# A change to a kernel

A Trainium2 kernel in raw Bass. Each change is traced through the code before it is run; then its result is given, and at the end why.

## The inputs

From the reference program:

~~~python
D_MODEL = 1024
BATCH = 1
SEQ = 1024
DEPTH = 1
D_MIX = D_MODEL
D_ATTN = D_MIX // 2
D_POOL = D_MIX - D_ATTN
N_DIFF_HEADS = 4
DIFF_QK_DIM = D_ATTN // (2 * N_DIFF_HEADS)
DIFF_V_DIM = 2 * DIFF_QK_DIM
POOL_WINDOWS = (2, 4, 8, 16)
N_POOL_GROUPS = len(POOL_WINDOWS)
POOL_GROUP_DIM = D_POOL // N_POOL_GROUPS
D_IN_PROJ = 3 * D_ATTN + D_POOL
N_EXPERTS = 32
TOP_K = 4
D_FF = D_MODEL
SWIGLU_LIMIT = 7.0
SWIGLU_ALPHA = 1.702
Q_BLOCK = 128
MOE_BLOCK = 128
RMS_EPS = 1e-5
kernel_name = "hymba_style_diffattn_pool_moe_block"
_drawn_inputs = setup_inputs
def setup_inputs(seed: int = 0) -> dict:
    key = jax.random.key(seed)
    ks = jax.random.split(key, 24)
    f32 = jnp.float32
    L = DEPTH
    def nrm(k, shape, scale):
        return jax.random.normal(k, shape, f32) * scale
    return {
        "x": nrm(ks[0], (BATCH, SEQ, D_MODEL), 1.0),
        "norm1_g": 1.0 + nrm(ks[1], (L, D_MODEL), 0.02),
        "w_in": nrm(ks[2], (L, D_MODEL, D_IN_PROJ), D_MODEL ** -0.5),
        "lambda_q1": nrm(ks[3], (L, DIFF_QK_DIM), 0.1),
        "lambda_k1": nrm(ks[4], (L, DIFF_QK_DIM), 0.1),
        "lambda_q2": nrm(ks[5], (L, DIFF_QK_DIM), 0.1),
        "lambda_k2": nrm(ks[6], (L, DIFF_QK_DIM), 0.1),
        "subln_g": 1.0 + nrm(ks[7], (L, DIFF_V_DIM), 0.02),
        "w_pool": nrm(ks[8], (L, N_POOL_GROUPS, POOL_GROUP_DIM, POOL_GROUP_DIM), POOL_GROUP_DIM ** -0.5),
        "b_pool": nrm(ks[9], (L, N_POOL_GROUPS, POOL_GROUP_DIM), 0.01),
        "pool_scale": 1.0 + nrm(ks[10], (L, D_POOL), 0.02),
        "w_out": nrm(ks[11], (L, D_MIX, D_MODEL), D_MIX ** -0.5),
        "norm2_g": 1.0 + nrm(ks[12], (L, D_MODEL), 0.02),
        "router_w": nrm(ks[13], (L, D_MODEL, N_EXPERTS), D_MODEL ** -0.5),
        "router_b": nrm(ks[14], (L, N_EXPERTS), 0.01),
        "w_gate": nrm(ks[15], (L, N_EXPERTS, D_MODEL, D_FF), D_MODEL ** -0.5),
        "b_gate": nrm(ks[16], (L, N_EXPERTS, D_FF), 0.01),
        "w_up": nrm(ks[17], (L, N_EXPERTS, D_MODEL, D_FF), D_MODEL ** -0.5),
        "b_up": nrm(ks[18], (L, N_EXPERTS, D_FF), 0.01),
        "w_down": nrm(ks[19], (L, N_EXPERTS, D_FF, D_MODEL), D_FF ** -0.5),
        "b_down": nrm(ks[20], (L, N_EXPERTS, D_MODEL), 0.01),
        "final_g": 1.0 + nrm(ks[21], (D_MODEL,), 0.02),
    }
def setup_inputs(seed=0):
    import zlib
    import numpy as np
    out = dict(_drawn_inputs(seed))
    spreads = {}
    factors = {'lambda_q2': 34.365,
     'b_gate': 8.0,
     'b_up': 22.425,
     'b_down': 8.0,
     'final_g': 7.554,
     'b_pool': 2.893}
    for name, (base, spread) in spreads.items():
        noise = np.random.default_rng([zlib.crc32(name.encode()), seed]).standard_normal(out[name].shape)
        drawn = base * np.exp(spread * noise) if base else spread * noise
        out[name] = __import__('jax').numpy.asarray(drawn.astype(out[name].dtype))
    for name, factor in factors.items():
        out[name] = (out[name] * factor).astype(out[name].dtype)
    return out
~~~

## The kernel

This version passes the check below. Parts that the changes do not touch are left out, as marked.

~~~python
import math
import numpy as np
import concourse.bass as bass
import concourse.mybir as mybir
from concourse.alu_op_type import AluOpType as ALU
from contextlib import ExitStack
ACT = mybir.ActivationFunctionType
AX = mybir.AxisListType.X
F32, BF16, I32, U32 = mybir.dt.float32, mybir.dt.bfloat16, mybir.dt.int32, mybir.dt.uint32
P = 128
S, D = 1024, 1024
TB, KC = S // P, D // P
D_ATTN, HEADS, DQK, DV = 512, 4, 64, 128
# ... lines 14 to 19 left out
HALF = 512
# ... lines 21 to 31 left out
class Order:
    def __init__(self, eng, sem, base=0):
        self.eng, self.sem, self.n, self.base = eng, sem, 0, base
    def did(self, ins):
        self.n += 1
        ins.then_inc(self.sem, 1)
    def need(self):
        if isinstance(self.base, int) and not self.base + self.n:
            return
        self.eng.wait_ge(self.sem, self.base + self.n)
# ... lines 42 to 45 left out
def rsqrt_mean(eng, order, out, sums, tmp, n):
# ... lines 47 to 51 left out
    for step in range(3):
# ... lines 53 to 59 left out
        order.did(eng.tensor_tensor(y if step < 2 else out, y, t, ALU.mult))
def rsqrt_mean_dve(dve, order, out, sums, tmp, n):
# ... lines 62 to 67 left out
    for step in range(3):
# ... lines 69 to 76 left out
        order.did(dve.scalar_tensor_tensor(y if step < 2 else out, t, 1.5, y, ALU.add, ALU.mult))
def layer(nc, d, rows, out):
    with ExitStack() as ctx:
        sb = lambda name, shape, dt=F32: ctx.enter_context(nc.sbuf_tensor(name, shape, dt))
        sem = lambda name: ctx.enter_context(nc.semaphore(name))
        ps = ctx.enter_context(nc.psum_tensor("ps", [P, 8, HALF], F32))
        x = sb("x", [P, TB, D])
        xn = sb("xn", [P, TB, D])
        hT = sb("hT", [P, KC, S])
        qk = sb("qk", [P, 2, KC, HALF])
        v = sb("v", [P, TB, D_ATTN])
        u_all = sb("u_all", [P, KC, HALF])
        ring = sb("w_ring", [P, 2, KC, HALF])
        qkT = qk[:, :, :, :].rearrange("p a (h c) n -> p a h (c n)", h=HEADS)
        uT = u_all[:, :, :].rearrange("p (g c) n -> p g (c n)", g=POOLS)
        w = [qk[:, 0], qk[:, 1], v[:, :, :], u_all[:, :, :], ring[:, 0], ring[:, 1]]
# ... lines 93 to 95 left out
        early = sb("early", [P, POOLS * P + 4 * DQK])
        wp = early[:, 0:POOLS * P].rearrange("p (g n) -> p g n", n=P)
        lam_in = early[:, POOLS * P:].rearrange("p (i n) -> p i n", n=DQK)
        bias = early[:, :].rearrange("p (i m e) -> p i m e", i=3, e=E)
        rw = sb("rw", [P, KC, E])
# ... lines 101 to 107 left out
        o_rms = sb("o_rms", [P, 5, HEADS])
        soft = sb("soft", [P, 8, 2])
        r0 = sb("r0", [P, 2, HEADS])
        junk = uT[:, 3]
        pool_a, pool_b = (v[:, 2 * i:2 * i + 2, :].rearrange("p a n -> p (a n)") for i in (2, 3))
        last_a, last_b = (ring[:, 1, 2 * i:2 * i + 2].rearrange("p a n -> p (a n)") for i in range(2))
        comb = xn[:, 6:8]
        combT = [xn[:, i].rearrange("p (k t) -> p k t", t=P) for i in (1, 2)]
        probs_a = [xn[:, 3, 0:HALF], xn[:, 3, HALF:D], xn[:, 6, HALF:D], xn[:, 7, HALF:D]]
        probs_b = [hT[:, 4 + i] for i in range(4)]
        ot = xn[:, 0, HALF:D]
        o4 = ot.rearrange("p (h t) -> p h t", h=HEADS)
        o_sq = xn[:, 0, 0:HALF].rearrange("p (h t) -> p h t", h=HEADS)
        mix_a, mixT = xn[:, 4:6].rearrange("p a (h n) -> p (a h) n", n=HALF), hT
# ... lines 122 to 124 left out
        h2 = [hT[:, 6], hT[:, 7], xn[:, 2], xn[:, 3]]
# ... lines 126 to 131 left out
        r.bias = bias
# ... lines 133 to 144 left out
        flat = hT[:, :, :].rearrange("p k n -> p (k n)")
        taken = [0]
        def of_hT(*shape, dt=F32):
# ... lines 148 to 151 left out
            assert taken[0] <= KC * S
# ... lines 153 to 158 left out
        xT, aT = of_hT(KC, SLOTS), of_hT(KC, SLOTS)
# ... lines 160 to 164 left out
        m_slot, m_iota, m_bias, m_at = of_hT(TB), of_hT(SLOTS), of_hT(3, KC), of_hT(1)
# ... lines 166 to 168 left out
        yT = x[:, 2:4].rearrange("p a n -> p (a n)")[:, 0:KC * SLOTS].rearrange("p (k n) -> p k n", n=SLOTS)
        t_rows, b_rows = x[:, 2], x[:, 5:7]
        past = x[:, 4, 0:MORE * E].rearrange("p (i e) -> p i e", e=E)
        pair = [ps[:, 2 * i:2 * i + 2, :].rearrange("p a (b n) -> p (a b) n", n=HALF // 2) for i in range(PAIRS)]
# ... lines 173 to 176 left out
        x2 = qk[:, :, :, :].rearrange("p a (b c) n -> p (a b) (c n)", c=2)
        junk_f, x_last = x[:, 7], xg
        small_f = x[:, 4, MORE * E:MORE * E + 10]
        ss_l, rstd_l, tmp_l = small_f[:, 0:2], small_f[:, 2:4], small_f[:, 4:10].rearrange("p (i h) -> p i h", h=2)
        x_in = [sem(f"x_in{b}") for b in range(TB)]
        vec_in, lam_ld, g2_in, wp_in, rw_in, rb_in = (sem(n) for n in ("vec_in", "lam_ld", "g2_in", "wp_in", "rw_in", "rb_in"))
        w_in = [sem(f"w_in{i}") for i in range(6)]
        biases_in = sem("biases_in")
        zeroed, zero_st = sem("zeroed"), [sem(f"zero_st{i}") for i in range(4)]
        consts, squares, normed, vec_ready = sem("consts"), sem("squares"), sem("normed"), sem("vec_ready")
# ... lines 187 to 192 stand in the diff
        out_mm, x1_ready, h2_ready, sq2 = (sem(n) for n in ("out_mm", "x1_ready", "h2_ready", "sq2"))
        row_mm, row_ev = sem("row_mm"), {"act": sem("row_act"), "dve": sem("row_dve")}
        logit_mm, topped, exp_top, scale_ready, hit_ready, gates_done = (sem(n) for n in (
            "logit_mm", "topped", "exp_top", "scale_ready", "hit_ready", "gates_done"))
        member_ready, rank_mm, sums, tables, cleared = (sem(n) for n in ("member_ready", "rank_mm", "sums", "tables", "cleared"))
        widths_ready, lists_ready = sem("widths_ready"), sem("lists_ready")
        order_r, gate_o = sem("order_r"), sem("gate_o")
        bias_mm, first_in, gate_mm, gate_read, bias_ready = (sem(n) for n in ("bias_mm", "first_in", "gate_mm", "gate_read", "bias_ready"))
        x1_st, h2_st = [sem(f"x1_st{b}") for b in range(TB)], [sem(f"h2_st{b}") for b in range(TB)]
        w_ready = [sem(f"w_ready{g}") for g in range(GROUPS)]
        onehot_ready, idx_mm, idx_ready = sem("onehot_ready"), sem("idx_mm"), sem("idx_ready")
        gathered, scattered, b_in = sem("gathered"), sem("scattered"), [sem(f"b_in{i}") for i in range(2)]
        turn_mm, back_mm = [sem(f"turn_mm{h}") for h in range(2)], [sem(f"back_mm{h}") for h in range(2)]
        xT_ready, a_ready = sem("xT_ready"), sem("a_ready")
        group_done, pair_free = sem("group_done"), sem("pair_free")
        gate_s, up_s, g_ready, sg_ready = sem("gate_s"), sem("up_s"), sem("g_ready"), sem("sg_ready")
        y_ready, order_e, passed = sem("y_ready"), sem("order_e"), sem("passed")
        m_go, m_w, m_hot, m_idx, m_tab, m_in = (sem(n) for n in ("m_go", "m_w", "m_hot", "m_idx", "m_tab", "m_in"))
        m_turn, m_x, m_mm, m_left, m_sg, m_a = (sem(n) for n in ("m_turn", "m_x", "m_mm", "m_left", "m_sg", "m_a"))
        m_back, m_y, m_out, m_order = (sem(n) for n in ("m_back", "m_y", "m_out", "m_order"))
        all_added, order_f, gf_in = sem("all_added"), sem("order_f"), sem("gf_in")
        squares_f, ready_f, ready_a, rstd_f, times_g = (sem(n) for n in ("squares_f", "ready_f", "ready_a", "rstd_f", "times_g"))
        last_in, last_z, last_sq, last_f, last_out = (sem(n) for n in ("last_in", "last_z", "last_sq", "last_f", "last_out"))
        jobs = [("norm", q, k, "act" if k % 2 else "dve") for q in range(2) for k in range(KC)]
        jobs += [(t, h, q, "act" if q else "dve") for t in ("q", "k") for h in range(4) for q in range(2)]
        first_late = len(jobs)
        rows_v = [("v", b, 0, "act") for b in range(TB)]
        rows_u = [("u", h, q, "act" if q else "dve") for h in range(4) for q in range(2)]
        rows_p = [[("pool", g, q, "dve") for q in range(2)] for g in range(POOLS)]
        slots_a = [[rows_v[1]]] + [[j] for j in rows_u[0:5]] + [[rows_v[2]] + rows_p[0], [rows_u[5]], [rows_u[6]] + rows_p[1], [rows_u[7]],
                   [rows_v[3]], [rows_v[4]], [rows_v[5]], [rows_v[6]], rows_p[2] + rows_p[3], [rows_v[7]]]
# ... lines 224 to 231 stand in the diff
        def emptied(n):
            who = jobs[n][3]
            return who, sum(j[3] == who for j in jobs[:n + 1])
        units = [(i, h) for i in range(TB) for h in range(HEADS)]
        turns = [sum(-(-(i + 1) // 4) for i, h in units[:u]) for u in range(len(units) + 1)]
        def width_of(eng, e):
            return eng.value_load(r.width[0:1, bass.ds(e + 1, 1)], min_val=0, max_val=len(WIDTHS) - 1)
        def past_first(eng, wide, body):
# ... lines 240 to 243 left out
        def others(eng, body, first=None, then=None, end=None):
# ... lines 245 to 247 left out
            with eng.If(n > 0):
                if end:
                    end()
                if first:
                    first()
# ... lines 253 to 265 left out
        with nc.Block() as block:
            @block.sync
            def _(sp):
# ... lines 269 to 275 left out
                for t, c in enumerate((0, 1, 2, 3)):
                    if t >= 2:
                        sp.wait_ge(job_done, 16 + 8 * (t - 1))
                    sp.dma_start(ring[:, t % 2], d["w_in"][0, :, c * HALF:(c + 1) * HALF].rearrange(
                        "(k p) n -> p k n", p=P)).then_inc(w_in[t], 16)
                for n in range(2):
                    if n:
                        sp.wait_ge(pooled, POOLS)
                    else:
                        sp.wait_ge(job_done, number[rows_v[TB - 1]] + 1)
                    sp.dma_start(ring[:, n], d["w_out"][0, :, n * HALF:(n + 1) * HALF].rearrange(
                        "(k p) n -> p k n", p=P)).then_inc(w_in[4 + n], 16)
                def weights(e, g):
                    src, c = sources[g]
                    return src[0, e, :, c * HALF:(c + 1) * HALF].rearrange("(k p) n -> p k n", p=P)
                sp.wait_ge(scored, 2 * len(units))
# ... lines 292 to 295 left out
                for b in range(TB):
                    if b == TB - 1:
                        sp.wait_ge(out_mm, 2 * TB)
                        for i, bias in enumerate((d["b_gate"], d["b_up"], d["b_down"])):
                            sp.dma_start(bias_rows[:, i, :], bias[0]).then_inc(biases_in, 16)
# ... lines 301 to 312 left out
                for e in range(E):
                    for g, (src, c) in enumerate(sources):
# ... lines 315 to 322 left out
                        sp.dma_start(w[g][:, :, :], src[0, e, :, c * HALF:(c + 1) * HALF].rearrange(
                            "(k p) n -> p k n", p=P)).then_inc(w_ready[g], 16)
                def body(i):
                    e = more_expert(sp, i)
                    sp.wait_ge(m_go, i + 1)
                    for g, (src, c) in enumerate(sources):
                        sp.dma_start(w[g][:, :, :], src[0, bass.ds(e, 1), :, c * HALF:(c + 1) * HALF].rearrange(
# ... lines 330 to 356 left out
            def _(pool):
# ... lines 358 to 370 left out
                pool.memset(hT[:, 0, :], 0.0).then_inc(zeroed, 1)
# ... lines 372 to 377 left out
                for i, dst in enumerate((rows.x1, rows.h2)):
                    for h in range(PAD // P):
                        z = 2 * i + h
                        pool.dma_start(dst[S + h * P:S + (h + 1) * P, :], hT[:, 0, :]).then_inc(zero_st[z], 16)
# ... lines 382 to 435 left out
                def rows_in(tab_e, h):
                    n = HALVES[h]
                    return pool.indirect_dma_start(out=xg[0:n, h, :], out_offset=None, in_=rows.h2[:, :],
                                                   in_offset=bass.IndirectOffsetOnAxis(ap=tab_e[0:n, h:h + 1].bitcast(U32), axis=0))
                def rows_add(tab_e, h):
                    n = HALVES[h]
                    return pool.indirect_dma_start(out=rows.x1[:, :], out_offset=bass.IndirectOffsetOnAxis(
                        ap=tab_e[0:n, h:h + 1].bitcast(U32), axis=0), in_=y[0:n, h, :], in_offset=None, compute_op=ALU.add)
# ... lines 444 to 488 left out
                def rows_of_last(nh):
                    for h in range(nh):
                        n = HALVES[h]
                        pool.indirect_dma_start(out=x_last[0:n, h, :], out_offset=None, in_=rows.x1[:, :],
                                                in_offset=bass.IndirectOffsetOnAxis(ap=last_tab[0:n, h:h + 1].bitcast(U32), axis=0)
                                                ).then_inc(last_in, 32 // nh)
                past_first(pool, wide[E - 1], rows_of_last)
                def last_rows_out(nh):
                    for h in range(nh):
# ... lines 498 to 500 left out
                        pool.indirect_dma_start(out=out[0], out_offset=bass.IndirectOffsetOnAxis(
                            ap=last_tab[0:n, h:h + 1].bitcast(U32), axis=0), in_=x_last[0:n, h, :], in_offset=None,
# ... lines 503 to 514 left out
                def last_rows_back():
                    for h, n in enumerate(HALVES):
                        pool.indirect_dma_start(out=rows.x1[:, :], out_offset=bass.IndirectOffsetOnAxis(
                            ap=last_tab[0:n, h:h + 1].bitcast(U32), axis=0), in_=y[0:n, h, :], in_offset=None).then_inc(last_out, 16)
# ... lines 519 to 531 left out
                others(pool, body, end=end, first=last_rows_back, then=lambda: pool.sem_inc(all_added, 1))
            @block.scalar
            def _(act):
# ... lines 535 to 548 left out
                act.activation(lam[:, 2:4], lam[:, 0:2], ACT.Exp).then_inc(lam_exp, 1)
                def empty(n):
                    what, a, b, who = jobs[n]
                    if who != "act":
                        return
                    act.wait_ge(job_done, n + 1)
                    bank = ps[:, bank_of(n), :]
                    if what == "norm":
                        if n == 1:
                            act.wait_ge(vec_ready, 1)
# ... lines 559 to 565 stand in the diff
                        if a == TB // 2:
                            act.wait_ge(pooled, POOLS - 1)
                        ins = act.activation(v[:, a, :], bank, ACT.Copy)
                    ins.then_inc(ev["act"], 1)
                for n in range(first_late + 1):
                    empty(n)
                def exps(step):
                    u, m = divmod(step, 2)
                    i, h = units[u]
                    act.wait_ge(biased, step + 1)
# ... lines 576 to 587 stand in the diff
                    for t in range(0, i + 1, 4):
                        w, tb = min(4, i + 1 - t), turns[u] + t // 4
                        act.wait_ge(turned, tb + 1)
                        act.activation(combT[u % 2][:, t:t + w, :], ps[:, 4 + tb % 2, 0:w * P].rearrange(
                            "p (a b) -> p a b", b=P), ACT.Copy).then_inc(turn_ev, 1)
                def mix(i):
                    act.wait_ge(oT_done, i + 1)
                    to = (mix_a if i < TB // 2 else mixT)[:, 0:HEADS, i * P:(i + 1) * P]
                    act.activation(to, ps[:, 6 + i % 2, :].rearrange(
                        "p (h t) -> p h t", h=HEADS), ACT.Copy, scale=g_sub).then_inc(mixed, 1)
                exps(0)
                exps(1)
                for u, (i, h) in enumerate(units):
# ... lines 601 to 611 stand in the diff
                        exps(2 * u + 3)
                mix(TB - 1)
                def exp_of(b):
                    act.wait_ge(topped, b + 1)
                    act.activation(e_top[:, b, :], top[:, b, 0:TOPK], ACT.Exp, bias=neg[:, b:b + 1],
                                   accum_out=total[:, b:b + 1]).then_inc(exp_top, 1)
                for b in range(TB):
                    if b:
                        exp_of(b - 1)
                    act.wait_ge(x1_ready, 2 * (b + 1))
                    if b == 0:
                        act.wait_ge(combined, len(units))
# ... lines 624 to 632 left out
                for i, at in enumerate((4, 5, 1)):
                    act.wait_ge(bias_mm, i + 1)
                    act.activation(bias[:, i], ps[:, at, 0:KC * E].rearrange("p (m e) -> p m e", e=E), ACT.Copy).then_inc(bias_ready, 1)
# ... lines 636 to 642 left out
                def sigmoid(e, c):
                    act.wait_ge(g_ready, e * 2 + c + 1)
                    act.activation(sg[:, :, :], gt[:, :, :], ACT.Sigmoid, scale=ALPHA).then_inc(sg_ready, 1)
                def back(e):
# ... lines 647 to 650 left out
                    with act.If(wide > 0):
                        for h, n in enumerate(HALVES):
                            act.wait_ge(back_mm[h], e + 2)
                            act.activation(y[0:n, h, :].rearrange("p (a n) -> p a n", a=2), ps[0:n, side:side + 2, :], ACT.Copy,
                                           scale=tab[e % 3][0:n, 2 + h:3 + h].bitcast(F32)).then_inc(y_ready, 1)
                    with act.Else():
                        act.wait_ge(pair_free, PAIRS + (e + 1) * GROUPS)
                        act.activation(y[:, 0, :], t_rows, ACT.Copy, scale=tab[e % 3][:, 2:3].bitcast(F32)).then_inc(y_ready, 2)
# ... lines 659 to 675 left out
                for b in range(SCALED):
                    act.wait_ge(times_g, b + 1)
                    act.activation(x2[:, b, :], x2[:, b, :], ACT.Copy, scale=rstd[:, b:b + 1]).then_inc(ready_a, 1)
# ... lines 679 to 688 left out
                def body(i):
# ... lines 690 to 692 left out
                    for c in range(2):
                        act.wait_ge(m_a, i * 4 + 2 * c + 1)
                        act.activation(sg[:, :, :], gt[:, :, :], ACT.Sigmoid, scale=ALPHA).then_inc(m_sg, 1)
                    for h, n in enumerate(HALVES):
                        act.wait_ge(m_back, i * 2 + h + 1)
                        ins = act.activation(y[0:n, h, :].rearrange("p (a n) -> p a n", a=2), ps[0:n, 4 + 2 * h:6 + 2 * h, :], ACT.Copy,
                                             scale=tab[0][0:n, 2 + h:3 + h].bitcast(F32))
# ... lines 700 to 702 left out
            def _(dve):
# ... lines 704 to 707 left out
                dve.reduce_sum(lam[:, 0:2], lam_in[:, 0:2, :], axis=AX).then_inc(lam_s, 1)
# ... lines 709 to 719 left out
                for first, end in ((0, 2), (2, 4), (4, 8)):
                    dve.wait_ge(squares, end)
                    c = slice(first, end)
                    rsqrt_mean_dve(dve, o, rstd[:, c], ss[:, c], tmp[:, :, c], D)
                    o.need()
                    for b in range(first, end):
# ... lines 726 to 733 left out
                def empty(n):
                    what, a, b, who = jobs[n]
                    if who != "dve":
                        return
                    dve.wait_ge(job_done, n + 1)
                    bank = ps[:, bank_of(n), :]
                    if what == "norm":
                        if n == 0:
                            dve.wait_ge(vec_ready, 1)
# ... lines 743 to 749 stand in the diff
                        ins = dve.tensor_scalar(uT[:, a, b * HALF:(b + 1) * HALF], bank, b_pool[:, a:a + 1],
                                                s_pool[:, a:a + 1], ALU.add, ALU.mult)
                    ins.then_inc(ev["dve"], 1)
                for n in range(first_late + 1):
                    empty(n)
                def window(g, adds, last):
                    if adds.start == 0:
                        if g == POOLS - 1:
                            dve.wait_ge(job_done, number[rows_u[-1]] + 1)
                        dve.wait_ge(ev["act"], emptied(number["u", g, 1, "act"])[1])
                        dve.wait_ge(ev["dve"], emptied(number["u", g, 0, "dve"])[1])
# ... lines 761 to 769 left out
                    if not last:
# ... lines 771 to 775 left out
                    o.did(dve.tensor_tensor(uT[:, g, 0:WMAX], src[:, 0:WMAX], uT[:, g, 0:WMAX], ALU.subtract))
                    dve.scalar_tensor_tensor(uT[:, g, WMAX:S], src[:, WMAX:S], 1.0 / 2 ** (g + 1), uT[:, g, WMAX:S],
                                             ALU.mult, ALU.subtract).then_inc(pooled, 1)
                def bias(step):
                    u, m = divmod(step, 2)
                    i, h = units[u]
                    s4, n = step % 4, (i + 1) * P
                    sc = ps[:, 2 * m:2 * m + 2, :].rearrange("p a b -> p (a b)")
# ... lines 784 to 792 stand in the diff
                    dve.wait_ge(exped, 2 * u + 2)
                    o.did(dve.reciprocal(r0[:, i % 2, h:h + 1], soft[:, a, 1:2]))
                    o.did(dve.reciprocal(soft[:, 4 + b, 1:2], soft[:, b, 1:2]))
                    o.need()
                    o.did(dve.scalar_tensor_tensor(soft[:, 4 + a, 1:2], soft[:, a, 1:2], soft[:, 4 + b, 1:2], neg_lam,
                                                   ALU.mult, ALU.mult))
                    o.need()
                    if u >= 2:
                        dve.wait_ge(turned, turns[u - 1])
                    probs = probs_a if u < UNITS_A else probs_b
                    dve.scalar_tensor_tensor(comb[:, u % 2, 0:n], probs[b][:, 0:n], soft[:, 4 + a, 1:2],
                                             probs[a][:, 0:n], ALU.mult, ALU.add).then_inc(combined, 1)
                def take_out(i):
                    dve.wait_ge(o_done, i + 1)
                    if i:
                        dve.wait_ge(oT_done, i)
                    dve.tensor_tensor(o4, ps[:, 6 + i % 2, :].rearrange("p (h t) -> p h t", h=HEADS),
                                      bcast(r0[:, i % 2, :], P), ALU.mult).then_inc(o_out, 1)
# ... lines 811 to 819 stand in the diff
                        bias(2 * u + 3)
                    if h == 0 and i >= 1:
                        take_out(i - 1)
                    if u == 3:
                        window(0, range(1), True)
                    elif u == 5:
                        window(1, range(2), True)
                    elif u == 8:
                        window(2, range(2), False)
                    elif u == 9:
                        window(2, range(2, 3), True)
                    elif u == 10:
                        window(3, range(2), False)
                    elif u == 11:
# ... lines 834 to 836 left out
                def residual(b, n):
                    dve.wait_ge(out_mm, 2 * b + n + 1)
                    xs = x[:, b, n * HALF:(n + 1) * HALF]
# ... lines 840 to 920 left out
                def first_tokens(order, tab_e):
                    token, empty = idx_f[:, 0], idx_f[:, 1]
# ... lines 923 to 926 left out
                    order.did(dve.tensor_scalar(empty, token, 0.0, None, ALU.is_equal))
                    order.need()
                    order.did(dve.tensor_tensor(empty, empty, r.pad[:, :], ALU.mult))
                    order.need()
                    return dve.scalar_tensor_tensor(tab_e[:, 0:2], empty, -1.0, token, ALU.add, ALU.add)
# ... lines 932 to 938 left out
                def tokens_of(order, tab_e):
                    token, empty, gate_sum = idx_f[:, 0], idx_f[:, 1], idx_f[:, 2]
# ... lines 941 to 945 left out
                    order.did(dve.tensor_scalar(empty, token, 0.0, None, ALU.is_equal))
                    order.did(dve.tensor_tensor(tab_e[:, 2:4].bitcast(F32), gate_sum, found[:, :, 4], ALU.add))
                    order.need()
                    order.did(dve.tensor_tensor(empty, empty, r.pad[:, :], ALU.mult))
                    order.need()
                    return dve.scalar_tensor_tensor(tab_e[:, 0:2], empty, -1.0, token, ALU.add, ALU.add)
# ... lines 952 to 964 left out
                def gate_in(e, n, c):
                    dve.wait_ge(group_done, e * GROUPS + 2 * c + 1)
                    dve.tensor_tensor(gt[:, :, 0:n], pair[2 * c % PAIRS][:, :, 0:n], bcast(r.bias[:, 0, 4 * c:4 * c + 4, e], n),
# ... lines 968 to 970 left out
                def up_in(e, n, c):
# ... lines 972 to 974 left out
                    dve.tensor_tensor(ut[:, :, 0:n], pair[(2 * c + 1) % PAIRS][:, :, 0:n], bcast(r.bias[:, 1, 4 * c:4 * c + 4, e], n),
# ... lines 976 to 982 left out
                def down_in(e, n, c):
# ... lines 984 to 986 left out
                    dve.tensor_tensor(yT[:, 4 * c:4 * c + 4, 0:n], pair[(4 + c) % PAIRS][:, :, 0:n],
                                      bcast(r.bias[:, 2, 4 * c:4 * c + 4, e], n), ALU.add).then_inc(pair_free, 1)
                def rows_down(e, c):
# ... lines 990 to 993 left out
                    dve.tensor_tensor(t_rows[:, c * HALF:(c + 1) * HALF], ps[:, 2 + 2 * c, :],
                                      b_rows[:, e % 2, c * HALF:(c + 1) * HALF], ALU.add).then_inc(pair_free, 1)
# ... lines 996 to 1017 left out
                def lists():
# ... lines 1019 to 1024 left out
                    o.did(dve.reduce_sum(which, past, axis=AX))
# ... lines 1026 to 1028 left out
                    o.did(dve.reduce_sum(first_of, past, axis=AX))
# ... lines 1030 to 1113 left out
                def body(i):
# ... lines 1115 to 1120 left out
                    t.did(dve.tensor_copy(m_bias[:, :, :].rearrange("p i m -> p (i m)"),
                                          r.bias[:, :, :, bass.ds(e, 1)].rearrange("p i m o -> p (i m o)")))
# ... lines 1123 to 1146 left out
                        dve.tensor_tensor(yT[:, 4 * c:4 * c + 4, :], pair[c][:, :, 0:SLOTS], bcast(m_bias[:, 2, 4 * c:4 * c + 4], SLOTS),
                                          ALU.add).then_inc(m_left, 1)
                    assert t.n < STEPS
                    dve.sem_inc(m_order, STEPS - t.n)
                others(dve, body, then=all_rows)
            @block.tensor
            def _(pe):
                pe.wait_ge(consts, 5)
# ... lines 1155 to 1163 stand in the diff
                                pe.wait_ge(ev["act"], 8)
                                pe.wait_ge(ev["dve"], 8)
                        if user_before(n) is not None:
                            who, count = emptied(user_before(n))
                            pe.wait_ge(ev[who], count)
                    bank = ps[:, bank_of(n), :]
                    for k in ks:
                        if what == "norm":
# ... lines 1172 to 1178 stand in the diff
                            ins = pe.matmul(bank, wp[:, a, :], uT[:, a, b * HALF:(b + 1) * HALF], start=True, stop=True)
# ... lines 1180 to 1187 stand in the diff
                    product(n, range(pieces(n)))
# ... lines 1189 to 1205 stand in the diff
                        ins = pe.transpose(ps[:, 6 + i % 2, h * P:(h + 1) * P], ot[:, h * P:(h + 1) * P], ident[:, :])
                    ins.then_inc(oT_done, 1)
                def turn(u):
                    i, h = units[u]
                    pe.wait_ge(combined, u + 1)
                    for t in range(0, i + 1, 4):
                        tb = turns[u] + t // 4
                        if tb >= 2:
                            pe.wait_ge(turn_ev, tb - 1)
                        for k in range(t, min(t + 4, i + 1)):
                            ins = pe.transpose(ps[:, 4 + tb % 2, (k - t) * P:(k - t + 1) * P],
                                               comb[:, u % 2, k * P:(k + 1) * P], ident[:, :])
                        ins.then_inc(turned, 1)
# ... lines 1219 to 1224 stand in the diff
                        ins = pe.matmul(ps[:, 6 + i % 2, h * P:(h + 1) * P], combT[u % 2][:, k, :], v[:, k, h * P:(h + 1) * P],
                                        start=k == 0, stop=k == i)
                    if h == HEADS - 1:
# ... lines 1228 to 1270 stand in the diff
                        pe.wait_ge(x1_ready, j - 3)
                    for k in ks:
                        mix = uT[:, k - 4] if k >= 4 else mix_a[:, k] if b < TB // 2 else mixT[:, k]
                        ins = pe.matmul(ps[:, j % 4, :], mix[:, b * P:(b + 1) * P], ring[:, n, k, :], start=k == 0, stop=k == KC - 1)
                    return ins
                def turn_row(b):
                    pe.wait_ge(x1_ready, 2 * b + 2)
                    if b:
# ... lines 1279 to 1286 left out
                def route(b):
# ... lines 1288 to 1292 left out
                    for k in range(KC):
                        ins = pe.matmul(ps[:, 6, b * E:(b + 1) * E], x1T[:, k, :], rw[:, k, :], start=k == 0, stop=k == KC - 1)
# ... lines 1295 to 1306 left out
                for b in range(TB):
                    pe.wait_ge(mixed, b + 1)
                    if b == 0:
                        pe.wait_ge(exped, 2 * len(units))
                        all_empty(len(jobs))
                    product_out(b, 0, range(4))
                    if b == 0:
                        values(len(units) - 1)
# ... lines 1315 to 1318 left out
                    product_out(b, 0, range(4, KC)).then_inc(out_mm, 1)
# ... lines 1320 to 1326 left out
                    product_out(b, 1, range(4, KC)).then_inc(out_mm, 1)
                turn_row(TB - 1)
                route(TB - 1)
                def turn_bias(i, at):
                    pe.wait_ge(biases_in, 48)
                    for m in range(KC):
# ... lines 1333 to 1339 left out
                whole = [(m, k) for m in range(4) for k in range(KC)]
                early = [(m, k) for m in (0, 2) for k in range(KC // 2)]
                late = [(m, k) for m in (0, 2) for k in range(KC // 2, KC)] + [(m, k) for m in (1, 3) for k in range(KC)]
                def columns(bank, g, n, rhs, tiles):
                    for m, k in tiles:
                        ins = pe.matmul(bank[:, m, 0:n], w[g][:, k, m * P:(m + 1) * P], rhs[:, k, 0:n],
                                        start=k == 0, stop=k == KC - 1)
                    return ins
                def index():
                    for h, n in enumerate(HALVES):
                        for b in range(TB):
                            ins = pe.matmul(ps[0:n, side, 6 * h:6 * h + 6], onehot[:, b, h * P:h * P + n], tok[:, b, :],
                                            start=b == 0, stop=b == TB - 1)
                    return ins
                def turn_in(h):
                    n = HALVES[h]
                    for k in range(KC):
                        ins = pe.transpose(turned_in[h][:, k, :], xg[0:n, h, k * P:(k + 1) * P], ident[0:n, 0:n])
                    return ins
                def back(h, at):
                    n = HALVES[h]
                    for k in range(KC):
# ... lines 1362 to 1364 left out
                def rows_of(g, ks):
                    for k in ks:
                        ins = pe.matmul(ps[:, 2 * (g % PAIRS), :], aT[:, k, 0:P], w[g][:, k, :], start=k == 0, stop=k == KC - 1)
# ... lines 1368 to 1382 left out
                first_index(slice(0, 2)).then_inc(idx_mm, 1)
# ... lines 1384 to 1386 left out
                first_index(slice(2, 6)).then_inc(gate_mm, 1)
# ... lines 1388 to 1398 left out
                def call(hints, wide, lo, hi):
                    if lo == hi:
                        hints[lo] = pe.mark_branch_hint_location()
                        pe.sem_inc(passed, 1)
                        return
                    mid = (lo + hi) // 2
                    with pe.If(wide > mid):
                        call(hints, wide, mid + 1, hi)
                        pe.sem_inc(passed, 1)
                    with pe.Else():
                        call(hints, wide, lo, mid)
                        pe.sem_inc(passed, 1)
                def expert(i, n):
                    e = nc.snap(e_reg, min_val=0, max_val=E - 1)
                    def product(g, rhs, tiles=whole):
                        return columns(pair[g % PAIRS], g, n, rhs, tiles)
# ... lines 1415 to 1420 left out
                    product(0, xT).then_inc(group_done, 1)
                    after = width_of(pe, e + 1)
                    with pe.If(e < E - 1):
                        pe.wait_ge(onehot_ready, e + 2)
                        index().then_inc(idx_mm, 1)
                    ready(1)
                    product(1, xT).then_inc(group_done, 1)
                    last = nc.snap(before, min_val=0, max_val=1)
                    with pe.If(last > 0):
# ... lines 1430 to 1437 left out
                    product(2, xT).then_inc(group_done, 1)
                    with pe.If(last > 0):
# ... lines 1440 to 1445 left out
                    product(3, xT).then_inc(group_done, 1)
# ... lines 1447 to 1453 left out
                    if i:
                        product(4, aT, early)
                    else:
                        rows_of(4, range(KC // 2))
                    pe.wait_ge(a_ready, e * 2 + 2)
                    pe.sem_inc(passed, 1)
                    (product(4, aT, late) if i else rows_of(4, range(KC // 2, KC))).then_inc(group_done, 1)
# ... lines 1461 to 1471 left out
                    (product(5, aT) if i else rows_of(5, range(KC))).then_inc(group_done, 1)
# ... lines 1473 to 1483 left out
                first, first_hints = width_of(pe, 0), {}
                call(first_hints, first, 0, len(WIDTHS) - 1)
# ... lines 1486 to 1490 left out
                turn_second(0, first)
                choose("first", first, first_hints)
# ... lines 1493 to 1506 left out
                def body(i):
                    pe.wait_ge(m_hot, i + 1)
                    index().then_inc(m_idx, 1)
# ... lines 1510 to 1549 left out
~~~

## The check

Each version is built for the chip and then run in the instruction-level simulator with its race detector on. The run must end, and the outputs must be finite and agree with the reference within bounds. A version can fail by a data race, a semaphore race, a deadlock, NaN or inf, wrong values, a read of memory that it has not written, or a refusal by the build. The simulator fills memory that was never written with NaN and refuses most reads of bytes that still belong to an earlier tile.

## Change 1, to the kernel above

~~~diff
--- before.py
+++ after.py
@@ -187,6 +187,7 @@
         vec_mm, job_done, lam_exp, rw_ready = sem("vec_mm"), sem("job_done"), sem("lam_exp"), sem("rw_ready")
         ev = {"act": sem("ev_act"), "dve": sem("ev_dve")}
         order_s, pool_s, lam_s = sem("order_s"), sem("pool_s"), sem("lam_s")
+        rows_free = sem("rows_free")
         pooled = sem("pooled")
         scored, biased, exped, combined = sem("scored"), sem("biased"), sem("exped"), sem("combined")
         turned, turn_ev, o_done, o_out, o_norm, oT_done, mixed = (sem(n) for n in ("turned", "turn_ev", "o_done", "o_out", "o_norm", "oT_done", "mixed"))
@@ -224,8 +225,11 @@
         jobs += [rows_v[0]] + [j for slot in slots_a for j in slot]
         number = {j: n for n, j in enumerate(jobs)}
         UNITS_A = len(slots_a)
+        turned_at = (HEADS - 2, HEADS - 1)
         tile_of = {"q": 0, "k": 1, "v": 2, "u": 3}
         def bank_of(n):
+            if n == len(jobs) - 1:
+                return 6
             return n % 8 if n < first_late else (1, 3)[(n - first_late) % 2]
         def user_before(n):
             return next((m for m in range(n - 1, -1, -1) if bank_of(m) == bank_of(n)), None)
@@ -559,7 +563,8 @@
                             act.wait_ge(zeroed, 2)
                         ins = act.activation(hT[:, b, a * HALF:(a + 1) * HALF], bank, ACT.Copy, scale=g_in[:, b:b + 1])
                     elif what in "qk":
-                        ins = act.activation(qkT[:, "qk".index(what), a, b * HALF:(b + 1) * HALF], bank, ACT.Copy)
+                        ins = act.activation(qkT[:, "qk".index(what), a, b * HALF:(b + 1) * HALF], bank, ACT.Copy,
+                                             scale=DQK ** -0.5 if what == "q" else 1.0)
                     elif what == "u":
                         ins = act.activation(uT[:, a, b * HALF:(b + 1) * HALF], bank, ACT.Copy)
                     elif what == "v":
@@ -576,12 +581,12 @@
                     if u >= 2:
                         act.wait_ge(combined, u - 1)
                     if u == UNITS_A:
-                        act.wait_ge(job_done, number[rows_v[TB - 1]] + 1)
+                        act.wait_ge(rows_free, 1)
                     n = (i + 1) * P
                     s4 = step % 4
                     probs = probs_a if u < UNITS_A else probs_b
                     act.activation(probs[s4][:, 0:n], ps[:, 2 * m:2 * m + 2, :].rearrange("p a b -> p (a b)")[:, 0:n],
-                                   ACT.Exp, bias=soft[:, s4, 0:1], scale=DQK ** -0.5,
+                                   ACT.Exp, bias=soft[:, s4, 0:1], scale=1.0,
                                    accum_out=soft[:, s4, 1:2]).then_inc(exped, 1)
                 def leave(u):
                     i, h = units[u]
@@ -601,11 +606,14 @@
                     if u < UNITS_A:
                         for job in slots_a[u]:
                             empty(number[job])
-                    elif u + 1 < len(units):
+                    elif u + 2 < len(units):
                         exps(2 * u + 2)
                         exps(2 * u + 3)
                     leave(u)
-                    if h == HEADS - 1 and i >= 1:
+                    if u + 2 == len(units):
+                        exps(2 * u + 2)
+                        exps(2 * u + 3)
+                    if h == turned_at[u >= UNITS_A] and i >= 1:
                         mix(i - 1)
                     if u < UNITS_A:
                         exps(2 * u + 2)
@@ -743,7 +751,8 @@
                             dve.wait_ge(zeroed, 2)
                         ins = dve.tensor_scalar(hT[:, b, a * HALF:(a + 1) * HALF], bank, g_in[:, b:b + 1], None, ALU.mult)
                     elif what in "qk":
-                        ins = dve.tensor_copy(qkT[:, "qk".index(what), a, b * HALF:(b + 1) * HALF], bank)
+                        ins = dve.tensor_scalar(qkT[:, "qk".index(what), a, b * HALF:(b + 1) * HALF], bank,
+                                                DQK ** -0.5 if what == "q" else 1.0, None, ALU.mult)
                     elif what == "u":
                         ins = dve.tensor_copy(uT[:, a, b * HALF:(b + 1) * HALF], bank)
                     elif what == "pool":
@@ -784,9 +793,7 @@
                     dve.wait_ge(scored, step + 1)
                     o.did(dve.tensor_tensor(sc[:, n - P:n], sc[:, n - P:n], mask[:, :], ALU.add))
                     o.need()
-                    o.did(dve.reduce_max(soft[:, 4 + s4, 0:1], sc[:, 0:n], axis=AX))
-                    o.need()
-                    dve.tensor_scalar(soft[:, s4, 0:1], soft[:, 4 + s4, 0:1], -DQK ** -0.5, None, ALU.mult).then_inc(biased, 1)
+                    dve.reduce_max(soft[:, s4, 0:1], sc[:, 0:n], axis=AX, negate=True).then_inc(biased, 1)
                 def combine(u):
                     i, h = units[u]
                     n, a, b = (i + 1) * P, (2 * u) % 4, (2 * u + 1) % 4
@@ -811,9 +818,12 @@
                 bias(0)
                 bias(1)
                 for u, (i, h) in enumerate(units):
+                    ahead = slots_a[u][:2] if u < UNITS_A and slots_a[u][0][0] == "pool" else []
+                    for job in ahead:
+                        empty(number[job])
                     combine(u)
                     if u < UNITS_A:
-                        for job in slots_a[u]:
+                        for job in slots_a[u][len(ahead):]:
                             empty(number[job])
                     if u + 1 < len(units):
                         bias(2 * u + 2)
@@ -1155,9 +1165,10 @@
                 pe.wait_ge(vec_in, 80)
                 pe.transpose(ps[:, 7, 0:25], vec_rows[:, :], ident[0:25, 0:25]).then_inc(vec_mm, 1)
                 pe.wait_ge(vec_ready, 1)
-                def product(n, ks):
+                def product(n, ks, first=0, last=None):
                     what, a, b, _ = jobs[n]
-                    if 0 in ks:
+                    last = pieces(n) - 1 if last is None else last
+                    if first in ks:
                         if what in tile_of and (a, b) == (0, 0):
                             pe.wait_ge(w_in[tile_of[what]], 16)
                             if what == "q":
@@ -1172,7 +1183,7 @@
                             pe.wait_ge(normed, 4 * a + k + 1)
                             ins = pe.transpose(bank[:, k * P:(k + 1) * P], xn[:, 4 * a + k, b * P:(b + 1) * P], ident[:, :])
                         elif what == "v":
-                            ins = pe.matmul(bank, hT[:, k, a * P:(a + 1) * P], ring[:, 0, k, :], start=k == 0, stop=k == KC - 1)
+                            ins = pe.matmul(bank, hT[:, k, a * P:(a + 1) * P], ring[:, 0, k, :], start=k == first, stop=k == last)
                         elif what == "pool":
                             pe.wait_ge(wp_in, 16)
                             pe.wait_ge(pooled, a + 1)
@@ -1180,8 +1191,9 @@
                         else:
                             ins = pe.matmul(bank, ring[:, tile_of[what] % 2, k, a * P:(a + 1) * P],
                                             hT[:, k, b * HALF:(b + 1) * HALF], start=k == 0, stop=k == KC - 1)
-                    if ks[-1] == pieces(n) - 1:
+                    if last in ks:
                         ins.then_inc(job_done, 1)
+                    return ins
                 def pieces(n):
                     return {"norm": 4, "pool": 1}.get(jobs[n][0], KC)
                 for n in range(first_late + 1):
@@ -1189,17 +1201,17 @@
                 def all_empty(n):
                     for who in ("dve", "act"):
                         pe.wait_ge(ev[who], sum(j[3] == who for j in jobs[:n]))
-                def scores(step):
-                    u, m = divmod(step, 2)
+                def scores(u):
                     i, h = units[u]
-                    if step >= 2:
-                        pe.wait_ge(exped, step - 1)
-                    part = slice(m * DQK, (m + 1) * DQK)
+                    if u:
+                        pe.wait_ge(exped, 2 * u)
                     for c in range(0, (i + 1) * P, HALF):
                         w = min(HALF, (i + 1) * P - c)
-                        ins = pe.matmul(ps[:, 2 * m + c // HALF, 0:w], qkT[part, 0, h, i * P:(i + 1) * P],
-                                        qkT[part, 1, h, c:c + w], start=True, stop=True)
-                    ins.then_inc(scored, 1)
+                        for m in range(2):
+                            part = slice(m * DQK, (m + 1) * DQK)
+                            ins = pe.matmul(ps[:, 2 * m + c // HALF, 0:w], qkT[part, 0, h, i * P:(i + 1) * P],
+                                            qkT[part, 1, h, c:c + w], start=True, stop=True)
+                    ins.then_inc(scored, 2)
                 def turn_out(i):
                     pe.wait_ge(o_norm, i + 1)
                     for h in range(HEADS):
@@ -1219,6 +1231,8 @@
                 def values(u):
                     i, h = units[u]
                     pe.wait_ge(turn_ev, turns[u + 1])
+                    if u == UNITS_A:
+                        all_empty(len(jobs))
                     if h == 0 and i >= 2:
                         pe.wait_ge(mixed, i - 1)
                     for k in range(i + 1):
@@ -1228,43 +1242,51 @@
                         ins.then_inc(o_done, 1)
                 all_empty(first_late)
                 scores(0)
-                scores(1)
                 for u, (i, h) in enumerate(units):
                     if u < UNITS_A:
                         todo = [number[job] for job in slots_a[u]]
                         whole = [n for n in todo if pieces(n) == KC]
                         short = [n for n in todo if n not in whole]
                         ahead = [] if whole else short
+                        final = u + 1 == UNITS_A
+                        lo, hi = range(KC // 2), range(KC // 2, KC)
                         for n in whole:
-                            product(n, range(KC // 2))
+                            if final:
+                                pe.wait_ge(mixed, TB // 2 - 1)
+                                product(n, hi, KC // 2, KC // 2 - 1).then_inc(rows_free, 1)
+                            else:
+                                product(n, lo)
                         for n in ahead[:2]:
                             product(n, range(1))
                         if u:
                             values(u - 1)
+                        if final:
+                            all_empty(len(jobs) - 1)
+                            scores(u + 1)
                         for n in whole:
-                            product(n, range(KC // 2, KC))
+                            if final:
+                                product(n, lo, KC // 2, KC // 2 - 1)
+                            else:
+                                product(n, hi)
                         for n in ahead[2:]:
                             product(n, range(1))
                     elif u + 1 < len(units):
-                        scores(2 * u + 2)
-                        scores(2 * u + 3)
+                        scores(u + 1)
                     if u + 1 == len(units):
                         values(u - 1)
                         turn_out(i - 1)
                         turn(u)
                         continue
                     turn(u)
-                    if h == HEADS - 1 and i >= 1:
+                    if h == turned_at[u >= UNITS_A] and i >= 1:
                         turn_out(i - 1)
                     if u >= UNITS_A:
                         values(u - 1)
                         continue
                     for n in short if whole else []:
                         product(n, range(1))
-                    if u + 1 == UNITS_A:
-                        all_empty(len(jobs))
-                    scores(2 * u + 2)
-                    scores(2 * u + 3)
+                    if not final:
+                        scores(u + 1)
                 def product_out(b, n, ks):
                     j = 2 * b + n
                     if ks[0] == 0 and j >= 4:
~~~

### Trace

1. The hunks in order.
- New semaphore `rows_free`.
- `turned_at = (2, 3)`; `bank_of` sends the last job to PSUM bank 6.
- ACT evacuation of q gains a scale of `DQK ** -0.5`.
- `exps` waits on `rows_free` at `u == UNITS_A`, and its Exp scale becomes 1.0.
- ACT loop: at u = 30 `exps` moves behind `leave`; `mix(i - 1)` moves to h = 2 for early units.
- DVE q/k evacuation becomes `tensor_scalar` with the same scale.
- `bias` loses one op and one `need`; `reduce_max(..., negate=True)` writes `soft[:, s4, 0:1]`.
- DVE loop: slots that start with pool jobs empty two jobs before `combine`.
- `product` gains `first`/`last` and returns `ins`.
- `scores(u)` handles both maps and increments `scored` by 2.
- `values` gains an `all_empty` at `UNITS_A`.
- PE loop: the final slot is split hi/lo, `scores(16)` sits in between, and `turn_out` moves.

2. Numbers. `first_late` = 16 + 16 = 32. `slots_a` has 1 + 5 + 1 + 1 + 1 + 1 + 4 + 1 + 1 = 16 entries, so `UNITS_A` = 16. Late jobs: v0 32, v1 33, u0..u4 34..38, v2 39, p0 40-41, u5 42, u6 43, p1 44-45, u7 46, v3..v6 47..50, p2 51-52, p3 53-54, v7 55. The last job is v7, emptied by ACT, in slot 15 (i=3, h=3). `turned_at[u >= UNITS_A]` gives 2 for u < 16 and 3 after.

3. Semaphore count. The visible list adds up to roughly 150 before the change, and this adds one more.

4. Scaling. `DQK ** -0.5` is 1/8, a power of two. Both evacuators scale q only (`if what == "q"`), so each query half carries it: q=0 by DVE, q=1 by ACT. The scores then arrive divided by 8, Exp uses scale 1.0, and the bias is minus the maximum. This matches the old `exp(s/8 - max/8)`. The mask value is now not divided by 8, which makes it only stronger. Both evacuations read PSUM and write fp32 SBUF, which is legal.

5. Does dropping the multiply leave a hazard in `bias`? `o.did(tensor_tensor)` and `o.need()` still stand before `reduce_max`, so the masked block is read after it lands. `reduce_max` now increments `biased`, and ACT waits on that. Overwriting `soft[:, s4, 0:1]` meets the read by step-4: `bias(2u+2)` follows `combine(u)`, which waits for `exped` 2u+2. Closed. The `negate` keyword's definition is not shown; a negated reduce output is what the arithmetic needs, and this is a small residual risk.

6. `scored` by 2. `ins.then_inc(scored, 2)` sits on the last matmul, which is m=1 of the last c. Matmuls complete in program order (the Trainium skill's TensorE page), so step 2u's and 2u+1's waits both see all data. That skill page set speaks of compute increments by 1, but the passing kernel has an activation with `.then_inc(y_ready, 2)`, so the builder takes 2. SP's `wait_ge(scored, 2 * len(units))` still reaches 64.

7. Do the two maps meet in one bank? They read partitions 0-63 and 64-127, two row tiles. The banks are 2m + c/512: {0,1} against {2,3}. Row tiles never share a bank. Reuse of the banks waits `exped` 2u, stricter than before, and ACT's exps were after DVE's masking.

8. Does the stricter wait close a cycle? `scores(u+1)` needs `exped` 2u+2, meaning `exps(2u+1)`. For u=17 ACT ran those at the end of its iteration 16's exps, which needed `scores(17)`, issued in PE iteration 16. For u=0, `exps(0)`, `exps(1)` precede the loop. For the early units, ACT's iteration u-1 ends with `exps(2u)`, `exps(2u+1)`, which need nothing of PE later than `scores(u)` at the end of PE iteration u-1. No cycle.

9. `turn_out` at h=2. At u=6 PE runs `turn(6)`, `turn_out(0)`; `values(3)` ran at u=4 and `take_out(0)` in DVE iteration 4. At u=14, `turn_out(2)` needs `take_out(2)` from DVE iteration 12. ACT's `mix(i - 1)` follows `leave(u)` in the same iteration, matching PE's order. The lines that raise `o_norm` are left out; DVE's loop around `take_out` is printed nearly whole and feeds it through `o_out`, available two units earlier. Nothing printed puts a later unit in front of it.

10. Final slot, hi half. PE waits `mixed` >= 3. `mix(2)` is in ACT iteration 14, so it is reachable: `turn_out(2)` is at PE u=14. Bank 6's users were O and oT of i=2; ACT's `mix(2)` read them last, so the wait frees bank 6. `product(55, range(4, 8), 4, 3)` has `first in ks`, so it does its waits; `user_before(55)` is job 30 (bank 30 % 8 = 6), DVE, long emptied. start is at k=4. `last` = 3 is not in hi, so only `rows_free` is raised.

11. Does anything disturb the open group in bank 6? Between the halves come `values(14)` (i=3, bank 7), `all_empty(55)`, and `scores(16)` with n=640 (banks 0 to 3). The bits are cleared per bank by a first matmul, so bank 6 keeps its partial sum. lo then runs k=0..3 with start false and stop at k=3, and raises `job_done` to 56. All eight k are summed once.

12. Banks 1 and 3 at `scores(16)`. `all_empty(55)` counts jobs 0..54. DVE empties p2 and p3 in iteration 14, and ACT empties v6 in iteration 13. All are earlier than anything depending on `scores(16)`, and v7 no longer needs those banks. Closed.

13. Is `rows_free` enough for `probs_b`? These are `hT[:, 4..7]`. `exps(32)` waits `rows_free`, raised after v7's reads of k=4..7; every earlier reader of hT precedes on PE. The lo half reads `hT[:, 0:4]`. mixT writes there begin with `mix(4)` after `oT_done` 5, which is later on PE. SP's w_out load into `ring[:, 0]` waits `job_done` 56, raised by the lo half. Closed.

14. v7's evacuation. ACT's iteration 15 empties job 55 first, waiting for PE's lo. PE before lo needs `mixed` 3 (ACT iteration 14), `turn_ev` of unit 14, `exped` 32 (ACT iteration 14) and the emptied jobs, so there is no cycle. Bank 6 is next written by `values(16)`, called at u=17, with `if u == UNITS_A: all_empty(len(jobs))` in front. `values(15)` at u=16 uses bank 7 and v rows 0 to 3. Rows 4 upwards are first read by `values(16)`. Closed.

15. DVE `ahead`. Only slot 14 begins with pool. PE issues jobs 51, 52 at the start of u=14; their banks' users 49, 50 were emptied by ACT iterations 12 and 13. DVE empties both, then `combine(14)`; PE's p3 after `values(13)` finds them emptied. `slots_a[u][len(ahead):]` leaves p3. Each job is emptied once, in order, so `emptied` counts hold. Slots 6 and 8 start with v or u, so `ahead` is empty.

16. Tail. At u=30 ACT runs `leave(30)`, then `exps(62)`, `exps(63)`. `leave(30)` needs `turn(30)`, which needs `combined` 31, which needs `exped` 62 from ACT iteration 29. `scores(31)` before it needs the same 62. At u=31 PE runs `values(30)`, `turn_out(6)`, `turn(31)`; `combine(31)` needs `exped` 64, already issued. Closed.

17. combT reuse. In early units `values(u-1)` precedes `turn(u)`; from 16 on `values(u-2)` does. ACT's overwrite waits on `turned`, so the older reader is finished.

18. Weighing. No fault was found. The riskiest new access is v7's split group in bank 6, closed by `pe.wait_ge(mixed, TB // 2 - 1)` in front and `all_empty(len(jobs))` in `values(16)` behind. The early overwrite of hT is closed by `rows_free`. What remains is the unseen `negate` keyword and the left-out `o_norm` code. The forecast is a pass.

Verdict before the run: it passes the check (chance of passing: 87 in 100).

### Result

The version passed the check. It also gave the right result on a Trainium2 chip.

## Why change 1 passed

A near version deadlocked:

~~~text
DeadlockException: Deadlock detected!
simulate(): machine quiescent with 27 timeline(s) still parked — deadlock:
  core 0 I-3084: parked on SemWait { wait: SyncWait { sync_type: semaphore, id: 131, ant_name: Some("job_done"), wait_mode: sem_ge_imm, wait_value: Some(56), wait_reg: None }, receive_overhead_ns: 8 }
  core 0 I-4855: parked on SemWait { wait: SyncWait { sync_type: semaphore, id: 141, ant_name: Some("scored"), wait_mode: sem_ge_imm, wait_value: Some(33), wait_reg: None }, receive_overhead_ns: 7 }
[cut]
~~~

From that version to this one:

~~~diff
--- before.py
+++ after.py
@@ -226,4 +226,5 @@
         number = {j: n for n, j in enumerate(jobs)}
         UNITS_A = len(slots_a)
+        turned_at = (HEADS - 2, HEADS - 1)
         tile_of = {"q": 0, "k": 1, "v": 2, "u": 3}
         def bank_of(n):
@@ -613,5 +614,5 @@
                         exps(2 * u + 2)
                         exps(2 * u + 3)
-                    if h == HEADS - 1 and i >= 1:
+                    if h == turned_at[u >= UNITS_A] and i >= 1:
                         mix(i - 1)
                     if u < UNITS_A:
@@ -1278,5 +1279,5 @@
                         continue
                     turn(u)
-                    if h == HEADS - 1 and i >= 1:
+                    if h == turned_at[u >= UNITS_A] and i >= 1:
                         turn_out(i - 1)
                     if u >= UNITS_A:
~~~

The weakest point is slot u = 15. There the tensor queue reaches `pe.wait_ge(mixed, TB // 2 - 1)`, a wait for 3, before it starts the last v job in PSUM bank 6. The third `mixed` comes from `mix(2)`, which needs `oT_done` 3 from `turn_out(2)` on that same tensor queue.

With `turned_at = (HEADS - 2, HEADS - 1)`, units below `UNITS_A` use h == 2. `turn_out(2)` and `mix(2)` then both run at u = 14, ahead of the wait.

In the near version both stood under `h == HEADS - 1`, so `turn_out(2)` came at u = 15, behind the wait. The tensor queue waited on its own later instruction. The message fits. ACT, which empties job 55 before `mix(2)`, is parked on `job_done` 56. DVE's `bias(32)` is parked on `scored` 33, because `scores(16)` also follows that wait. The tensor queue's own parked line is likely in the cut part.

The rule comes from the code: a queue may wait only for increments that do not depend on its own later instructions. Bank 6 itself is safe: the `mixed` wait stands before the group, and `all_empty(len(jobs))` inside `values(16)` after it.

The trace in hindsight. The forecast was right, and step 10 decided it: it places `mix(2)` in ACT iteration 14 and `turn_out(2)` at PE u=14, the exact point where the near version broke. Step 14 also rules out a cycle around job 55, and step 9 supplies the h = 2 numbers. Recounted: 16 slots, jobs 32 to 55, `exped` 62 from ACT iteration 29. Step 5 rested on a guess about `negate`, and step 9 on left-out `o_norm` lines. The matching output shows that the `negate` form does no harm here, but not its sign: a shift of either sign cancels against the row sums as long as nothing overflows. The completed run settles that the `o_norm` chain does not block. The chip's right result agrees with both.

To carry over. When a wait is added in the middle of a queue's loop so that a PSUM bank can be reused early, trace the awaited increment back through the other engines and check that its source on the same queue was issued ahead of the wait.
